# A change to a kernel

A Trainium2 kernel in Tile. Each change is traced through the code before it is run; then its result is given, and at the end why.

## The inputs

From the reference program:

~~~python
D_MODEL = 1024
BATCH = 1
SEQ = 1024
DEPTH = 1
MLA_HEADS = 8
MLA_Q_LORA = 256
MLA_KV_LORA = 128
MLA_NOPE_DIM = 64
MLA_ROPE_DIM = 32
MLA_V_DIM = 64
ROPE_THETA = 10000.0
Q_BLOCK = 128
SC_DIM = 256
SC_WIDTH = 3
SSD_HEADS = 4
SSD_HEAD_DIM = 64
SSD_GROUPS = 2
SSD_STATE = 128
SSD_CONV_WIDTH = 4
SSD_CHUNK = 128
FFN_DIM = 2816
FFN_CONV_WIDTH = 3
NORM_EPS = 1e-6
MLA_QK_DIM = MLA_NOPE_DIM + MLA_ROPE_DIM
MLA_OUT = MLA_HEADS * MLA_V_DIM
SSD_DIM = SSD_HEADS * SSD_HEAD_DIM
SSD_CONV_DIM = SSD_DIM + 2 * SSD_GROUPS * SSD_STATE
SSD_IN = SSD_DIM + SSD_CONV_DIM + SSD_HEADS
IN_WIDTHS = (MLA_Q_LORA, MLA_KV_LORA, MLA_ROPE_DIM, SC_DIM, SC_DIM, SC_DIM, SSD_IN)
IN_SPLITS = tuple(int(v) for v in np.cumsum(IN_WIDTHS)[:-1])
D_IN = sum(IN_WIDTHS)
D_MIX = MLA_OUT + SC_DIM + SSD_DIM
kernel_name = "hybrid_mla_shortconv_ssd_convffn"
~~~

The reference program's inputs, by name, type and shape:

~~~text
x: float32 [1, 1024, 1024]
positions: int32 [1, 1024]
norm_mix_pre: float32 [1, 1024]
norm_mix_post: float32 [1, 1024]
norm_ffn_pre: float32 [1, 1024]
norm_ffn_post: float32 [1, 1024]
w_in: float32 [1, 1024, 2212]
mla_q_norm: float32 [1, 256]
mla_w_q_up: float32 [1, 256, 768]
mla_kv_norm: float32 [1, 128]
mla_w_kv_up: float32 [1, 128, 1024]
sc_conv_w: float32 [1, 3, 256]
ssd_conv_w: float32 [1, 4, 768]
ssd_conv_b: float32 [1, 768]
ssd_dt_bias: float32 [1, 4]
ssd_a_log: float32 [1, 4]
ssd_d: float32 [1, 4]
ssd_norm: float32 [1, 256]
w_out: float32 [1, 1024, 1024]
ffn_w_up: float32 [1, 1024, 5632]
ffn_conv_w: float32 [1, 3, 5632]
ffn_conv_b: float32 [1, 5632]
ffn_w_down: float32 [1, 2816, 1024]
~~~

## The kernel

This version passes the check below. Parts that the changes do not touch are left out, as marked.

~~~python
import math
from contextlib import ExitStack
import concourse.bass as bass
import concourse.tile as tile
from concourse import mybir
from concourse._compat import with_exitstack
F32 = mybir.dt.float32
F32R = mybir.dt.float32r
BF16 = mybir.dt.bfloat16
I32 = mybir.dt.int32
AF = mybir.ActivationFunctionType
ALU = mybir.AluOpType
PSUM = bass.MemoryType.PSUM
DRAM = bass.MemoryType.DRAM
D = 1024
T = 1024
H = 8
# ... lines 18 to 21 left out
FFN = 2816
# ... lines 23 to 26 left out
NT = T // 128
NJ = FFN // 128
# ... lines 29 to 37 left out
def trunk(ctx: ExitStack, tc: tile.TileContext, x, xt, pos, cp, cst, amask, gains, wqkv, win, wqn, wqr, wkn,
          wv, wout, wup, wdn, out):
    nc = tc.nc
    pe, act, dve, pool, sp = nc.tensor, nc.scalar, nc.vector, nc.gpsimd, nc.sync
    def newpool(stack, name, bufs=1, **kw):
        if kw.get("space") is not DRAM:
            kw.setdefault("reuse_waits", "tile")
        return stack.enter_context(tc.tile_pool(name=name, bufs=bufs, **kw))
    const = newpool(ctx, "const")
    small = newpool(ctx, "small")
    wst = newpool(ctx, "wst")
# ... lines 49 to 61 left out
    def load_raw(src, w=1024):
        if more and more[2] % 3 == 2:
            raw = more[0].tile([128, 1024], F32, name="xraw")
        else:
            raw = wst.tile([128, 1024], F32, name="raw", bufs=2)
        if more:
            more[2] += 1
        sp.dma_start(out=raw[:, 0:w], in_=src)
        return raw
    more = []
    def split_w(raw, w=1024, eng=None):
        if more and more[1] % 4 == 3:
            hi = more[0].tile([128, 1024], F32R, name="xhi")
            lo = more[0].tile([128, 1024], F32R, name="xlo")
        else:
            hi = wst.tile([128, 1024], F32R, name="whi", bufs=3)
            lo = wst.tile([128, 1024], F32R, name="wlo", bufs=3)
# ... lines 79 to 81 left out
        (eng or pool).tensor_tensor(out=lo[:, 0:w], in0=raw[:, 0:w], in1=hi[:, 0:w].bitcast(F32), op=ALU.subtract)
        return hi, lo
    def load_w(src, w=1024):
        return split_w(load_raw(src, w), w)
    def mm3(ps, ah, al, bh, bl, start, stop):
        pe.matmul(ps, ah, bh, start=start, stop=False)
        pe.matmul(ps, ah, bl, start=False, stop=False)
        return pe.matmul(ps, al, bh, start=False, stop=stop)
    def rsqrt(sp_, v, n, tag, bufs=2):
# ... lines 91 to 102 left out
    def rsqrt_act(sp_, v, n, tag, bufs=2):
        y = sp_.tile([128, n], F32, name=tag + "_y", bufs=bufs)
        t = sp_.tile([128, n], F32, name=tag + "_t", bufs=bufs)
        act.activation(t, v, AF.Sqrt)
        dve.reciprocal(out=y, in_=t)
        dve.tensor_tensor(out=t, in0=y, in1=y, op=ALU.mult)
        dve.scalar_tensor_tensor(out=t, in0=t, scalar=-0.5, in1=v, op0=ALU.mult, op1=ALU.mult)
        dve.scalar_tensor_tensor(out=y, in0=t, scalar=1.5, in1=y, op0=ALU.add, op1=ALU.mult)
        return y
# ... lines 112 to 123 left out
    def bank(tag="sk"):
# ... lines 125 to 138 left out
    def mean_square(t):
        xk = st1.tile([128, D], F32, name="xk", bufs=4)
        junk = st1.tile([128, D], BF16, name="junk", bufs=1)
        sp.dma_start(out=xk, in_=x[t * 128:(t + 1) * 128, :])
        act.activation(junk, xk, AF.Square, accum_out=x_ss[:, t:t + 1])
# ... lines 144 to 163 left out
        act.activation(hs, ang, AF.Sin, scale=0.5)
# ... lines 165 to 167 left out
    with ExitStack() as g0:
        st = newpool(g0, "st0")
# ... lines 170 to 173 left out
        for _ in range(10):
# ... lines 175 to 218 left out
        sp.dma_start(out=dr, in_=sb)
        sp.dma_start(out=dst, in_=dr.rearrange("a b -> (a b)").partition_broadcast(dst.shape[0]))
    col_to_rows(rx, NT, small, rB, "rx")
    with ExitStack() as g2:
        st = newpool(g2, "st2")
# ... lines 224 to 229 left out
        sp.dma_start(out=rope_d, in_=tb)
        jk = st.tile([128, 256], BF16, name="jk")
# ... lines 232 to 235 left out
        v2 = st.tile([128, 2, NT], F32, name="v2")
# ... lines 237 to 251 left out
        for i in range(3):
            g = par("qn", i) if i < 2 else par("kvn")
            for hf in range(2):
# ... lines 255 to 260 left out
                dh, dl = qkvT[i][:, 0, ts], qkvT[i][:, 1, ts]
# ... lines 262 to 269 left out
        lo, hi = slice(0, 16), slice(16, 32)
        for a_, b_, op in ((lo, hi, ALU.subtract), (hi, lo, ALU.add)):
# ... lines 272 to 282 left out
        sp.dma_start(out=krope_d, in_=ks.bitcast(F32))
# ... lines 284 to 288 left out
    xp = newpool(a, "xp")
    xbc = [xp.tile([128, 2, T], F32, name=f"xbc{i}") for i in range(3)]
    marks = []
    def in_tile(src, after=None):
# ... lines 293 to 312 left out
    s_ = al.tile([128, 32], F32, name="s_")
    s2 = al.tile([128, 32], F32, name="s2")
# ... lines 315 to 342 left out
    sp.dma_start(out=acs_d.rearrange("c h l -> (c h) l"), in_=acr)
    for i in range(6):
        u = in_tile(win[i], last_sq if i == 2 else None)
        if i == 1:
            tc.add_manual_dep(first_tr.ins, marks[2].ins.name,
                              mybir.DependencyInfo(mybir.DependencyClass.NoSync, mybir.DependencyReason.DATA),
                              reason="the norms of c_q and c_kv take that long")
        acc = ut.tile([128, T], F32, name="acc", bufs=1)
        act.activation(acc, u, AF.Identity, scale=par("sdw", i * 4 + 3), bias=par("sdb", i))
# ... lines 352 to 356 left out
    with ExitStack() as g4:
        st = newpool(g4, "st4")
# ... lines 359 to 366 left out
        for hf in range(2):
            ts = slice(hf * 512, (hf + 1) * 512)
            pp = [bank(), bank()]
            for j in range(2):
                cs = slice(j * 128, (j + 1) * 128)
                for k in range(2):
                    mm3(pp[j], whv[:, k, cs], wlv[:, k, cs], qT[k][:, 0, ts], qT[k][:, 1, ts], k == 0, k == 1)
            for j in range(2):
                t1 = st.tile([128, 512], F32, name="t1", bufs=2)
                t2 = st.tile([128, 512], F32, name="t2", bufs=1)
# ... lines 377 to 381 left out
                dve.tensor_tensor(out=qr[:, 1, :], in0=t1, in1=qr[:, 0, :].bitcast(F32), op=ALU.subtract)
                sp.dma_start(out=qrope_d[j, :, :, ts], in_=qr.bitcast(F32))
    ss = ExitStack()
# ... lines 385 to 389 left out
    for c in range(NT):
        cs = slice(c * 128, (c + 1) * 128)
        aB = sd.tile([128, 4, 128], F32, name="aB", bufs=2)
        sp.dma_start(out=aB, in_=acs_d[c].rearrange("h l -> (h l)").partition_broadcast(128))
# ... lines 394 to 396 left out
        for h in range(4):
            dve.scalar_tensor_tensor(out=dg[:, h, :], in0=aB[:, h, :], scalar=acs[:, c * 4 + h:c * 4 + h + 1],
                                     in1=maskT, op0=ALU.subtract, op1=ALU.add)
        act.activation(dg, dg, AF.Exp)
        px = bank()
        for i in range(2):
            pe.transpose(px[:, i * 128:(i + 1) * 128], xs[:, i, cs], ident)
        for i in range(2):
            pe.transpose(px[:, 256 + i * 128:256 + (i + 1) * 128], Bm[:, i, cs], ident)
# ... lines 406 to 408 left out
        if c < NT - 1:
            bt = sd.tile([128, 256], F32, name="bt")
            act.copy(bt, px[:, 256:512])
            xe = sd.tile([128, 4, 64], F32, name="xe")
            dve.tensor_tensor(out=xe, in0=xd, in1=dg[:, :, 127:128].broadcast_to([128, 4, 64]), op=ALU.mult)
        psc = bank()
        for g in range(2):
            pe.matmul(psc[:, g * 128:(g + 1) * 128], Bm[:, g, cs], Cm[:, g, cs], start=True, stop=True)
        M = dg
        dve.tensor_tensor(out=M.rearrange("p (g r) l -> p g r l", g=2),
                          in0=psc[:, 0:256].rearrange("p (g l) -> p g l", g=2).unsqueeze(2).broadcast_to(
                              [128, 2, 2, 128]),
                          in1=dg.rearrange("p (g r) l -> p g r l", g=2), op=ALU.mult)
        if c > 0:
            Cd = sd.tile([128, 4, 128], F32, name="Cd")
            dve.tensor_tensor(out=Cd.rearrange("p (g r) l -> p g r l", g=2),
                              in0=Cm[:, :, cs].unsqueeze(2).broadcast_to([128, 2, 2, 128]),
                              in1=eB.rearrange("p (g r) l -> p g r l", g=2), op=ALU.mult)
        py = bank()
# ... lines 428 to 432 left out
        if c < NT - 1:
            pst = bank()
# ... lines 435 to 441 left out
            else:
                dve.tensor_tensor(out=new, in0=prev, in1=eB[:, :, 127:128].broadcast_to([128, 4, 64]), op=ALU.mult)
                dve.tensor_tensor(out=new, in0=new, in1=pv, op=ALU.add)
            prev = new
        for i in range(2):
            dve.scalar_tensor_tensor(out=yz[:, i, cs], in0=xs[:, i, cs], scalar=par("dsk", i),
                                     in1=py[:, i * 128:(i + 1) * 128], op0=ALU.mult, op1=ALU.add)
            dve.tensor_tensor(out=yz[:, i, cs], in0=yz[:, i, cs], in1=y[6 + i][:, cs], op=ALU.mult)
        sq = sd.tile([128, 2, 128], F32, name="sq")
        act.activation(sq, yz[:, :, cs], AF.Square)
        for i in range(2):
            pe.matmul(py[:, 256:258], sq[:, i, :], ones, start=i == 0, stop=i == 1)
        dve.tensor_scalar(out=vs[:, c:c + 1], in0=py[:, 256:257], scalar1=1.0 / 256, scalar2=EPS, op0=ALU.mult,
                          op1=ALU.add)
# ... lines 456 to 460 left out
    ss.close()
    for i in range(2):
# ... lines 463 to 465 left out
        acc = ut.tile([128, T], F32, name="acc", bufs=1)
        act.activation(acc, uc, AF.Copy, scale=par("scw", i * 3 + 2))
        taps(acc, uc, "scw", i, 3)
        ub = in_tile(win[10 + 3 * i])
        dve.tensor_tensor(out=y[4 + i], in0=acc, in1=ub, op=ALU.mult)
    a.close()
# ... lines 472 to 474 left out
    b = ExitStack()
    psb = newpool(b, "psb", bufs=2, space=PSUM)
    def sbank(tag):
        return psb.tile([128, 512], F32, name=tag, bufs={"po": 1, "pt": 3, "S": 4}[tag])
# ... lines 479 to 486 left out
    sp.dma_start(out=mstrip, in_=amask)
    for i in range(2):
        sp.dma_start(out=Kt[i][rope0[i]:rope0[i] + ROPE].bitcast(F32), in_=krope_d)
# ... lines 490 to 495 left out
    raw = load_raw(wv, 512)
    act.copy(wvb[0], raw[:, 0:512])
    pool.tensor_tensor(out=wvb[1], in0=raw[:, 0:512], in1=wvb[0].bitcast(F32), op=ALU.subtract)
    def values(q, V, g):
        t = 2 * g
        pv = sbank("pt")
        for u in range(2):
            ts = slice((t + u) * 128, (t + u + 1) * 128)
            ds = slice(q * 256, (q + 1) * 256)
# ... lines 505 to 507 left out
        act.copy(V[:, t:t + 2, :, 0:64], pvv)
        dve.tensor_tensor(out=V[:, t:t + 2, :, 64:128], in0=pvv, in1=V[:, t:t + 2, :, 0:64].bitcast(F32),
                          op=ALU.subtract)
# ... lines 511 to 516 left out
    def first_rows(K, hf, src):
        ts = slice(hf * 512, (hf + 1) * 512)
        act.copy(K[0:64, 0, ts], src[0:64, :])
        return dve.tensor_tensor(out=K[0:64, 1, ts], in0=src[0:64, :], in1=K[0:64, 0, ts].bitcast(F32),
                                 op=ALU.subtract)
    def project(pr):
        cs = slice(pr * 128, (pr + 1) * 128)
# ... lines 524 to 526 left out
        for hf in range(2):
            ts = slice(hf * 512, (hf + 1) * 512)
            pk = sbank("S")
            mm3(pk, wkh[:, cs], wkl[:, cs], kvT[:, 0, ts], kvT[:, 1, ts], True, True)
            if pr:
                act.copy(kst[:, ts], pk)
            else:
                first_rows(Kt[0], hf, pk)
                rest.append((kst, ts, pk))
        for hf in range(2):
            ts = slice(hf * 512, (hf + 1) * 512)
            pq_ = sbank("S")
            for k in range(2):
                mm3(pq_, wqh[:, k, cs], wql[:, k, cs], qT[k][:, 0, ts], qT[k][:, 1, ts], k == 0, k == 1)
            if pr:
                act.copy(qst[:, ts], pq_)
            else:
                last = first_rows(Qt[0], hf, pq_)
                rest.append((qst, ts, pq_))
        for dst, ts, ps in rest:
            (dve.tensor_copy if dst is qst else act.copy)(dst[64:128, ts], ps[64:128, :])
        stage[pr] = kst, qst
        return None if pr else last
    def prepare(h):
        pr, eo = divmod(h, 2)
        if eo == 0:
            last = project(pr)
        K, Q = Kt[eo], Qt[eo]
        rows = slice(eo * 64, eo * 64 + 64)
        for dst, src in ((K, stage[pr][0]), (Q, stage[pr][1])) if h else ():
            pool.tensor_copy(dst[rows, 0, :], src[rows, :])
            last = pool.tensor_tensor(out=dst[rows, 1, :], in0=src[rows, :], in1=dst[rows, 0, :].bitcast(F32),
                                      op=ALU.subtract)
        for j in range(2):
            r0 = rope0[eo] + 16 * j
            sp.dma_start(out=Q[r0:r0 + 16].bitcast(F32), in_=qrope_d[j, 16 * h:16 * (h + 1)])
        return last
    def a8(own):
        return own.tile([128, 4, 512], F32R, name="a8", bufs=3 if own is keep else 11)
    ysp = {}
    def split_y(tp, kh, own):
        ts = slice(tp * 256, (tp + 1) * 256)
        w_ = ysp[tp, kh] = a8(own)
        for k in range(4):
            act.copy(w_[:, k, 0:256], y[4 * kh + k][:, ts])
            dve.tensor_tensor(out=w_[:, k, 256:512], in0=y[4 * kh + k][:, ts], in1=w_[:, k, 0:256].bitcast(F32),
                              op=ALU.subtract)
    def scores(h, g):
# ... lines 575 to 578 left out
        for jj in range(2):
            j = 2 * g + jj
            n = (j + 1) * 128
            qs = slice(j * 128, (j + 1) * 128)
            p = wk_.tile([128, T], F32, name="P", bufs=7)
            first = n if n <= 512 else min(512, n - 256)
            for c, (c0, e_) in enumerate(((0, first), (first, n - first))[:1 + wide]):
                S = sbank("S")
                w = max(256, e_)
                last_score[0] = mm3(S[:, 0:w], Q[:, 0, qs], Q[:, 1, qs], K[:, 0, c0:c0 + w], K[:, 1, c0:c0 + w], True, True)
                dve.tensor_tensor_reduce(out=p[:, c0:c0 + e_], in0=S[:, 0:e_],
                                         in1=mstrip[:, T - n + c0:T - n + c0 + e_], scale=1.0, scalar=-3e38,
                                         op0=ALU.add, op1=ALU.max, accum_out=m[:, 2 * c + jj:2 * c + jj + 1])
            P.append(p)
# ... lines 593 to 596 left out
        for jj in range(2):
            j = 2 * g + jj
            n = (j + 1) * 128
            last_exp[0] = act.activation(P[jj][:, 0:n], P[jj][:, 0:n], AF.Exp, scale=SCALE, bias=m[:, jj:jj + 1],
                                         accum_out=lsum[:, h, j:j + 1])
        return P
    def transposed(P, g, kk):
        pt = sbank("pt")
        if kk == g:
# ... lines 606 to 610 left out
            sl = slice(128, 512)
            parts = ((2 * g, 256), (2 * g + 1, 0))
        else:
# ... lines 614 to 620 left out
            sl = slice(0, 512)
            parts = ((2 * kk, 0), (2 * kk + 1, 256))
        act.copy(pth[:, sl], pt[:, sl])
        dve.tensor_tensor(out=ptl[:, sl], in0=pt[:, sl], in1=pth[:, sl].bitcast(F32), op=ALU.subtract)
        return pth, ptl, parts
    def weighted(h, g, kk, V, pth, ptl, parts):
        last = orders[h == H - 1].index(g) % 2
        if not last and kk == 0:
            po[0] = sbank("po")
        o = po[0][:, (g % 2) * 256:(g % 2 + 1) * 256]
        for z, (kb, c0) in enumerate(parts):
            pe.matmul(o, V[:, kb, h % 4, :], pth[:, c0:c0 + 256], start=kk == 0 and z == 0, stop=False)
            pe.matmul(o, V[:, kb, h % 4, :], ptl[:, c0:c0 + 256], start=False, stop=kk == g and z == 1)
        if last and kk == g:
# ... lines 635 to 637 left out
            act.copy(tmp, po[0][64:128, :])
            dve.tensor_tensor(out=y[pr][eo * 64:eo * 64 + 64, G * 512:(G + 1) * 512], in0=po[0][0:64, :], in1=tmp,
                              op=ALU.add)
            if eo and G == (h < H - 1):
                normalise(pr)
    def normalise(pr):
        if pr == 3:
            raw = [load_raw(wout[k]) for k in (4, 5)]
            with tc.issue_after(prepared.ins):
                for k in (4, 5):
                    wk[k] = split_w(raw[k - 4])
# ... lines 649 to 657 left out
        rows_out[0] = sp.dma_start(out=ld.rearrange("a (j q) -> (a j) q", q=128), in_=lr)
        lB = wk_.tile([128, T], F32, name="lB")
        for eo in range(2):
            spread[0] = sp.dma_start(out=lB[eo * 64:(eo + 1) * 64, :], in_=ld[eo].partition_broadcast(64))
# ... lines 662 to 667 left out
    def drain(n):
        while len(queue) > n:
            weighted(*queue.pop(0))
    prepared = prepare(0)
    orders = (0, 1, 2, 3), (3, 2, 1, 0)
    steps = [(h, g) for h in range(H) for g in orders[h == H - 1]]
    ahead = [scores(*steps[i]) for i in range(1)]
    for i, (h, g) in enumerate(steps):
        if i % 4 == 0:
            if h % 4 == 0:
# ... lines 678 to 681 left out
                with tc.issue_after(last_score[0].ins):
# ... lines 683 to 686 left out
        if i + 1 < len(steps):
            ahead.append(scores(*steps[i + 1]))
        P = ahead.pop(0)
        for kk in range(g + 1):
            queue.append((h, g, kk, V, *transposed(P, g, kk)))
            drain(2)
    drain(0)
    b.close()
    ac = newpool(acts, "ac", bufs=11)
    more.extend((newpool(acts, "wx"), 2, 0))
    cpool = ExitStack()
    psc = newpool(cpool, "psc", space=PSUM)
    def cbank():
        return psc.tile([128, 512], F32, name="cb", bufs=6)
    x2_d = dram.tile([T, D], F32, name="x2_d")
    cw = ExitStack()
    split_y(1, 1, ac)
    split_y(3, 1, ac)
    with tc.issue_after(rows_out[0].ins), tc.issue_after(last_exp[0].ins):
        wk[6] = load_w(wout[6])
    with tc.issue_after(spread[0].ins):
# ... lines 708 to 710 left out
    ypool_s.close()
    rs_ = ExitStack()
# ... lines 713 to 715 left out
    gpost = cgp.tile([128, D], F32, name="gpost")
    sp.dma_start(out=gpost, in_=gains[0].partition_broadcast(128))
    cwk = newpool(cw, "cwk")
    gpre = cwk.tile([128, D], F32, name="gpre")
    sp.dma_start(out=gpre, in_=gains[1].partition_broadcast(128))
    ops = {"11": [a8(ac), a8(ac)], "21": [a8(ac), a8(ac)]}
    hrow = [None] * NT
    H0, H1 = slice(0, 512), slice(512, 1024)
    def put(nm, src, t):
        if nm not in ops:
            own = {"T2": (keep, keep), "22": (keep, ac)}.get(nm, (ac, ac))
            ops[nm] = [a8(o_) for o_ in own]
        ts = slice((t % 4) * 128, (t % 4 + 1) * 128)
        pt = psc.tile([128, 512], F32, name="tp", bufs=2)
        for q in range(4):
            pe.transpose(pt[:, q * 128:(q + 1) * 128], src[:, q * 128:(q + 1) * 128], ident)
        hA, hB = ops[nm]
        ptv = pt.rearrange("p (k t) -> p k t", k=4)
        act.copy(hA[:, :, ts], ptv)
        dve.tensor_tensor(out=hB[:, :, ts], in0=ptv, in1=hA[:, :, ts].bitcast(F32), op=ALU.subtract)
    def sum_put(nm, t, eng, late=False):
        h0, h1 = hrow[t - 4], hrow[t]
        if nm == "22":
            put(nm, h1[:, H1], t)
            return
        if nm == "T1":
            dst, a_, b_ = h1[:, H0], h1[:, H0], h0[:, H0]
        elif nm == "T2":
            dst, a_, b_ = h1[:, H0], h1[:, H1], h1[:, H0]
        elif nm == "T3":
            dst, a_, b_ = h0[:, H0], h1[:, H0], h0[:, H0]
        else:
            dst = cwk.tile([128, 512], F32, name="t4", bufs=2) if t < 6 else h0[:, H1]
            a_, b_ = h0[:, H1], h1[:, H0]
        eng.tensor_tensor(out=dst, in0=a_, in1=b_, op=ALU.subtract)
        if late:
            return dst
        put(nm, dst, t)
    korder = ((4, 5, 6, 7, 0, 1, 2, 3), (1, 2, 3, 0, 7, 6, 5, 4), (6, 5, 4, 7, 0, 1, 2, 3))
    def out_weights(g):
        r = {k: wk[k] for k in korder[g][:3 if g else 4]}
        for k in korder[g][len(r):]:
            r[k] = split_w(load_raw(wout[k]), eng=dve if k % 2 or not g else pool)
# ... lines 759 to 761 left out
    def out_products(g, grp, ws):
        po = [[cbank(), cbank()] for _ in grp]
        for ki, k in enumerate(korder[g]):
            wh, wl = ws[k]
            for i, t in enumerate(grp):
                w_ = ysp[t // 2, k // 4][:, k % 4, :]
                c0 = (t % 2) * 128
                for dh in range(2):
                    ds = slice(dh * 512, (dh + 1) * 512)
                    mm3(po[i][dh], w_[:, c0:c0 + 128], w_[:, 256 + c0:384 + c0], wh[:, ds], wl[:, ds], ki == 0, ki == 7)
        return po
    def load_x(grp):
        r = []
        for t in grp:
            for dh in range(2):
                xk = cxk.tile([128, 512], F32, name="xk", bufs=5)
                act.dma_start(out=xk, in_=x[t * 128:(t + 1) * 128, dh * 512:(dh + 1) * 512])
                r.append(xk)
        return r
    def norms(grp, po, xks):
        jk = cwk.tile([128, 512], BF16, name="jk2")
        n = len(grp)
        def mean(ss):
            v = cwk.tile([128, 3], F32, name="v1", bufs=2)
            dve.tensor_tensor(out=v[:, 0:n], in0=ss[:, 0:n, 0], in1=ss[:, 0:n, 1], op=ALU.add)
            dve.tensor_scalar(out=v[:, 0:n], in0=v[:, 0:n], scalar1=1.0 / D, scalar2=EPS, op0=ALU.mult, op1=ALU.add)
            return rsqrt_act(cwk, v[:, 0:n], n, f"rn{n}")
        ss1 = cwk.tile([128, 3, 2], F32, name="ss1", bufs=2)
        ss2 = cwk.tile([128, 3, 2], F32, name="ss2", bufs=2)
        for i, t in enumerate(grp):
            if t in (0, 4, 6, 7):
                m = cwk.tile([128, D], F32, name="mxa", bufs=2)
            elif t in (1, 5):
                m = cmr.tile([128, D], F32, name="mxb", bufs=2)
            else:
                m = cwk.tile([128, D], F32, name="mxc", bufs=2)
            hrow[t] = m
            for dh in range(2):
                ds = slice(dh * 512, (dh + 1) * 512)
                act.activation(jk, po[i][dh], AF.Square, accum_out=ss1[:, i, dh:dh + 1])
                dve.tensor_tensor(out=m[:, ds], in0=po[i][dh], in1=gpost[:, ds], op=ALU.mult)
        r1 = mean(ss1)
        for i, t in enumerate(grp):
            m = hrow[t]
            for dh in range(2):
                ds = slice(dh * 512, (dh + 1) * 512)
                dve.scalar_tensor_tensor(out=m[:, ds], in0=m[:, ds], scalar=r1[:, i:i + 1], in1=xks[2 * i + dh],
                                         op0=ALU.mult, op1=ALU.add)
                act.activation(jk, m[:, ds], AF.Square, accum_out=ss2[:, i, dh:dh + 1])
            act.dma_start(out=x2_d[t * 128:(t + 1) * 128, :], in_=m)
        r2 = mean(ss2)
        for c_ in (H0, H1):
            for i, t in enumerate(grp):
                m = hrow[t][:, c_]
                dve.scalar_tensor_tensor(out=m, in0=m, scalar=r2[:, i:i + 1], in1=gpre[:, c_], op0=ALU.mult,
                                         op1=ALU.mult)
                if t < 4:
                    put("11" if c_ is H0 else "21", m, t)
    grps = ((0, 1, 4), (5, 2, 3), (6, 7))
    with tc.issue_after(spread[0].ins), tc.issue_after(last_exp[0].ins):
        ws = out_weights(0)
    po = out_products(0, grps[0], ws)
    xks = load_x(grps[0])
    ws = out_weights(1)
    norms(grps[0], po, xks)
# ... lines 827 to 829 left out
    xks = load_x(grps[1])
# ... lines 831 to 834 left out
    norms(grps[1], po, xks)
# ... lines 836 to 841 left out
    xks = load_x(grps[2])
    g_d = dram.tile([NJ, 128, T], F32, name="g_d")
    NE = 3
    fr = ExitStack()
    def half(w, c):
        return [v_[:, c].rearrange("p (k c) -> p k c", k=4) for v_ in w]
    def first_weights(j, rg):
        ta = split_w(rg)
        return {"11": half(ta, H0), "12": half(ta, H1)}
    wts = [first_weights(j, load_raw(wup[j])) for j in range(NE)]
    norms(grps[2], po, xks)
    rs_.close()
    fa = newpool(fr, "fa", side="right")
    fb = newpool(fr, "fb", side="right")
    fu = newpool(fr, "fu", side="right")
    def sab_weights(w, rg, ru, eng):
        sab = fa.tile([128, 1024], F32, name="sab")
        eng.tensor_tensor(out=sab[:, H0], in0=ru[:, H0], in1=ru[:, H1], op=ALU.add)
        eng.tensor_tensor(out=sab[:, H1], in0=sab[:, H0], in1=rg[:, H0], op=ALU.subtract)
        tb = split_w(sab, eng=dve if w is wts[2] else pool)
        w.update({"S1": half(tb, H0), "S2": half(tb, H1)})
        return sab
    def scd_weights(w, rg, ru, sab=None):
        scd = fb.tile([128, 1024], F32, name="scd")
        if sab is None:
            dve.tensor_tensor(out=scd[:, H0], in0=ru[:, H0], in1=ru[:, H1], op=ALU.add)
            dve.tensor_tensor(out=scd[:, H1], in0=scd[:, H0], in1=rg[:, H0], op=ALU.subtract)
            sab = scd
        dve.tensor_tensor(out=scd[:, H0], in0=rg[:, H0], in1=ru[:, H0], op=ALU.subtract)
        dve.tensor_tensor(out=scd[:, H1], in0=rg[:, H1], in1=sab[:, H1], op=ALU.subtract)
        tc_ = split_w(scd, eng=dve if w is wts[2] else pool)
        dh_ = ft.tile([128, 512], F32R, name="a22h", bufs=2)
        dl_ = ft.tile([128, 512], F32R, name="a22l", bufs=2)
        act.copy(dh_, ru[:, H1])
        pool.tensor_tensor(out=dl_, in0=ru[:, H1], in1=dh_.bitcast(F32), op=ALU.subtract)
        w.update({"S3": half(tc_, H0), "S4": half(tc_, H1), "22": half((dh_, dl_), H0)})
    def product(ps, a_, b_, w, start, c=slice(0, 512)):
        wh, wl = w[a_]
        hA, hB = ops[b_]
        for k in range(4):
            for i, (l_, r_) in enumerate(((wh, hA), (wh, hB), (wl, hA))):
                pe.matmul(ps[:, c], l_[:, k, :], r_[:, k, c], start=start and k == 0 and i == 0,
                          stop=k == 3 and i == 2, skip_group_check=not start or c.stop - c.start < 512)
    def conv(dst, i, u):
        act.activation(dst, u, AF.Identity, scale=par("fcw", i * 3 + 2), bias=par("fcb", i))
        taps(dst, u, "fcw", i, 3)
    def pair_first(j, w, early):
        ug = fu.tile([128, T], F32, name="ug", bufs=3)
        b_ = cbank()
        product(b_, "11", "11", w, True)
        act.copy(ug[:, H0], b_)
        if not early:
            return ug, b_
        a_ = cbank()
        product(a_, "12", "21", w, True)
        dve.tensor_tensor(out=ug[:, H0], in0=a_, in1=ug[:, H0], op=ALU.add)
        return ug, b_
    def pair_s1(j, w, ug, b_, early):
        if j < NJ - 1:
            uu = ft.tile([128, T], F32, name="uu", bufs=3)
        else:
            uu = fu.tile([128, T], F32, name="ug", bufs=3)
        c_ = cbank()
        product(c_, "S1", "T1", w, True)
        act.copy(uu[:, H1], c_)
        if not early:
            pair_p2(w, ug)
        return c_, uu
    def pair_p2(w, ug):
        a_ = psc.tile([128, 512], F32, name="tp", bufs=2)
        product(a_, "12", "21", w, True)
        dve.tensor_tensor(out=ug[:, H0], in0=a_, in1=ug[:, H0], op=ALU.add)
    def pair_s2(j, w, ug, b_):
        product(b_, "S2", "T2", w, False)
        act.copy(ug[:, H1], b_)
    def pair_s3(w, b_, uu):
        product(b_, "S3", "T3", w, False)
        dve.tensor_tensor(out=uu[:, H1], in0=b_, in1=uu[:, H1], op=ALU.add)
    def pair_s4(j, w, ug, b_, c_, uu, s3=True):
        product(c_, "S4", "22", w, False)
        dve.tensor_tensor(out=ug[:, H1], in0=c_, in1=ug[:, H1], op=ALU.add)
        if s3:
# ... lines 924 to 932 stand in the diff
        act.activation(cg, cg, AF.Silu)
        conv(cu, NJ + j, uu)
        if j < NJ - 2:
            dve.tensor_tensor(out=uu, in0=cg, in1=cu, op=ALU.mult)
            sp.dma_start(out=g_d[j], in_=uu)
# ... lines 938 to 949 stand in the diff
    for j in range(NE):
        sab_weights(wts[j], *raws(j), pool if j < 2 else dve)
    for nm in ("T1", "T2", "22", "T3", "T4"):
        if nm == "T4":
            put("T4", t4, 4)
            put("T4", t5, 5)
        for t in (6, 7):
            sum_put(nm, t, dve)
    cb_ = []
    for c in (slice(0, 256), slice(256, 512)):
        if c.start:
            cw.close()
            fs = ExitStack()
            ft = newpool(fs, "ft")
        for j in range(NE):
            if c.start == 0:
                cb_.append(cbank())
            product(cb_[j], "S1", "T1", wts[j], c.start == 0, c)
        for j in range(NE):
            ug, b_ = fst[j]
            product(b_, "S2", "T2", wts[j], False, c)
            act.copy(ug[:, 512 + c.start:512 + c.stop], b_[:, c])
    cu_ = []
    for j in range(NE):
        uu = ft.tile([128, T], F32, name="uu", bufs=3)
        act.copy(uu[:, H1], cb_[j])
        cu_.append((cb_[j], uu))
    for j in range(NE):
        scd_weights(wts[j], *raws(j))
        pair_s4(j, wts[j], *fst[j], *cu_[j])
        if j:
            pair_end(j - 1, wts[j - 1], *fst[j - 1], *cu_[j - 1])
    def weights(j):
        rg, ru = raws(j)
# ... lines 984 to 1011 stand in the diff
        if j < NJ - 1:
            wts.append(weights(j + 1))
        if j == NJ - 1:
            cu_.append(pair_s1(j, wts[j], *fst[j], True))
            pair_s3(wts[j], fst[j][1], cu_[j][1])
        if j >= NE:
            pair_s4(j, wts[j], *fst[j], *cu_[j], j < NJ - 1)
        if j < NJ - 1:
# ... lines 1020 to 1188 stand in the diff
def _layout(i):
    import numpy as np
    f = np.float32
    L = {}
    x = np.asarray(i["x"])[0]
    L["x"] = x
    L["xt"] = x.T.reshape(KD, 128, T)
    L["pos"] = np.asarray(i["positions"])[0].reshape(NT, 128).T
    cp = np.zeros((128, NCP), f)
    def put(name, arr, at=0):
        c = _COLS[name] + at
        cp[:, c:c + arr.shape[1]] = arr
    def cols(v):
        return np.asarray(v).reshape(-1, 128).T
    put("gmix", cols(i["norm_mix_pre"][0]))
    for name, key, n, w in (("scw", "sc_conv_w", 2, 3), ("sdw", "ssd_conv_w", 6, 4), ("fcw", "ffn_conv_w", 44, 3)):
        put(name, np.asarray(i[key])[0].reshape(w, n, 128).transpose(2, 1, 0).reshape(128, n * w))
    put("sdb", cols(i["ssd_conv_b"][0]))
    put("fcb", cols(i["ffn_conv_b"][0]))
    put("qn", cols(i["mla_q_norm"][0]))
    put("kvn", cols(i["mla_kv_norm"][0]))
    put("sdn", cols(i["ssd_norm"][0]))
    put("dsk", cols(np.repeat(np.asarray(i["ssd_d"])[0], 64)))
    put("dtb", np.broadcast_to(np.asarray(i["ssd_dt_bias"])[0], (128, 4)))
    put("alog", np.broadcast_to(np.asarray(i["ssd_a_log"])[0], (128, 4)))
    inv = (1.0 / (10000.0 ** (np.arange(0, ROPE, 2, dtype=np.float64) / ROPE))).astype(f)
    put("invf", np.broadcast_to(inv, (128, 16)))
    L["cp"] = cp
    r = np.arange(128)
    low = r[:, None] > r[None, :]
    L["cst"] = np.concatenate([np.eye(128, dtype=f), np.where(low, 0.0, 1.0).astype(f),
                               np.where(low, NEG, 0.0).astype(f)], axis=1)
    L["amask"] = np.concatenate([np.zeros((128, T - 128), f), np.where(low.T, NEG, 0.0).astype(f)], axis=1)
    L["gains"] = np.stack([np.asarray(i[k])[0] for k in ("norm_mix_post", "norm_ffn_pre", "norm_ffn_post")])
    w = np.asarray(i["w_in"])[0]
    L["wqkv"] = np.concatenate([w[:, 0:416], w[:, 2208:2212]], axis=1).reshape(KD, 128, NQ)
    def ctile(m):
        k = m.shape[0] // 128
        return m.reshape(k, 128, m.shape[1]).transpose(1, 0, 2).reshape(128, k * m.shape[1])
    starts = [1440 + 128 * j for j in range(6)] + [1184, 1312]
    for j in range(2):
        starts += [672 + 128 * j, 928 + 128 * j, 416 + 128 * j]
    L["win"] = np.stack([ctile(w[:, s:s + 128]) for s in starts])
    wq = np.asarray(i["mla_w_q_up"])[0].reshape(256, H, QK)
    L["wqn"] = ctile(wq[:, :, :NOPE].reshape(256, 512))
    L["wqr"] = ctile(np.concatenate([wq[:, :, NOPE:NOPE + 16].reshape(256, 128),
                                     wq[:, :, NOPE + 16:].reshape(256, 128)], axis=1))
    wkv = np.asarray(i["mla_w_kv_up"])[0].reshape(128, H, NOPE + VD)
    L["wkn"] = wkv[:, :, :NOPE].reshape(128, 512)
    L["wv"] = wkv[:, :, NOPE:].reshape(128, 512)
    L["wout"] = np.asarray(i["w_out"])[0].reshape(8, 128, D)
    wu = np.asarray(i["ffn_w_up"])[0]
    L["wup"] = wu.reshape(KD, 128, 2 * NJ, 128).transpose(2, 1, 0, 3).reshape(2 * NJ, 128, 1024)
    L["wdn"] = np.asarray(i["ffn_w_down"])[0].reshape(NJ, 128, D)
    return {k: np.ascontiguousarray(L[k]) for k in _INS}
def kernel(**inputs):
# ... lines 1245 to 1250 left out
    o = nc.dram_tensor("out_0", (T, D), F32, kind="ExternalOutput").ap()
# ... lines 1252 to 1254 left out
    return r.results[0]["out_0"].reshape(1, T, D)
~~~

## The check

Each version is built for the chip and then run in the instruction-level simulator with its race detector on. The run must end, and the outputs must be finite and agree with the reference within bounds. A version can fail by a data race, a semaphore race, a deadlock, NaN or inf, wrong values, a read of memory that it has not written, or a refusal by the build. The simulator fills memory that was never written with NaN and refuses most reads of bytes that still belong to an earlier tile. Tile gives a tile its slot at its first write; tiles of one tag take their slots in the order in which the code first writes them, while other ready work may be reordered; a deadlock over slots is found when the kernel is built.

## Change 1, to the kernel above

~~~diff
--- before.py
+++ after.py
@@ -924,9 +924,9 @@
             pair_s3(w, b_, uu)
     def pair_end(j, w, ug, b_, c_, uu):
         product(b_, "22", "T4", w, False)
-        copied[0] = act.copy(uu[:, H0], b_)
         if j == NJ - 1:
             return
+        act.copy(uu[:, H0], b_)
         gate(j, ug, uu, ft.tile([128, T], F32, name="cg"), ft.tile([128, T], F32, name="cu"))
     def gate(j, ug, uu, cg, cu):
         conv(cg, j, ug)
@@ -938,12 +938,7 @@
         else:
             dve.tensor_tensor(out=ug, in0=cg, in1=cu, op=ALU.mult)
             late_g.append((j, ug))
-    copied = [None]
     late_g = []
-    def write_late(after):
-        j, g = late_g.pop(0)
-        with tc.issue_after(after.ins):
-            sp.dma_start(out=g_d[j], in_=g)
     def raws(j):
         return load_raw(wup[j]), load_raw(wup[NJ + j])
     fst = [pair_first(j, wts[j], True) for j in range(NE)]
@@ -984,28 +979,6 @@
         w = first_weights(j, rg)
         scd_weights(w, rg, ru, sab_weights(w, rg, ru, dve))
         return w
-    nst = 0
-    last_split = [None, None, None]
-    def operands(g, w):
-        nonlocal nst
-        if nst % 7 >= 3:
-            hi = dk.tile([128, 1024], F32R, name="oh", bufs=4)
-            lo = dk.tile([128, 1024], F32R, name="ol", bufs=4)
-        else:
-            hi = wst.tile([128, 1024], F32R, name="whi", bufs=3)
-            lo = wst.tile([128, 1024], F32R, name="wlo", bufs=3)
-        nst += 1
-        act.copy(hi[:, H0], g)
-        last_split[1] = dve.tensor_tensor(out=lo[:, H0], in0=g, in1=hi[:, H0].bitcast(F32), op=ALU.subtract)
-        last_split[0] = act.copy(hi[:, H1], w)
-        last_split[2] = pool.tensor_tensor(out=lo[:, H1], in0=w, in1=hi[:, H1].bitcast(F32), op=ALU.subtract)
-        return hi, lo
-    def queued(really=True):
-        stack = ExitStack()
-        if really:
-            for i_ in list(last_split):
-                stack.enter_context(tc.issue_after(i_.ins))
-        return stack
     for j in range(NE - 1, NJ):
         if j >= NE:
             pair_s2(j, wts[j], *fst[j])
@@ -1020,169 +993,232 @@
             fst.append(pair_first(j + 1, wts[j + 1], j == NJ - 2))
         if j < NJ - 2:
             cu_.append(pair_s1(j + 1, wts[j + 1], *fst[j + 1], False))
-        if j == NJ - 1:
-            ready = operands(load_raw(g_d[0])[:, H0], load_raw(wdn[0])[:, H0])
         pair_end(j, wts[j], *fst[j], *cu_[j])
-    last_pair = (NJ - 1, fst[-1][0], cu_[-1][1], fa.tile([128, T], F32, name="sab"), fb.tile([128, T], F32, name="scd"))
-    cpool.close()
+    last = (NJ - 1, fst[-1][0], cu_[-1][1])
+    cgs = [fa.tile([128, T], F32, name="sab"), fb.tile([128, T], F32, name="scd")]
+    b_last = fst[-1][1]
     fs.close()
+    by_hand = ExitStack()
+    by_hand.enter_context(tc.manual_schedule(engines={pe.engine, act.engine, dve.engine}))
+    SUB, ADD = ALU.subtract, ALU.add
+    def low(eng, lo, src, hi):
+        eng.tensor_tensor(out=lo, in0=src, in1=hi.bitcast(F32), op=ALU.subtract)
+    def ew(eng, dst, a_, b_, op):
+        eng.tensor_tensor(out=dst, in0=a_, in1=b_, op=op)
     acts.close()
     more.clear()
     ds_ = ExitStack()
-    psd = newpool(ds_, "psd", bufs=4, space=PSUM)
-    st_ = newpool(ds_, "st", bufs=4)
-    w2_ = newpool(ds_, "w2", bufs=4)
-    gw = newpool(ds_, "gw", bufs=4)
+    dka = newpool(ds_, "dka", bufs=2)
+    xp = {i: newpool(ds_, f"x{i}p", bufs=6) for i in (3, 4, 2, 1)}
     ab = newpool(ds_, "ab")
-    dk = newpool(ds_, "dk")
+    dkb = newpool(ds_, "dkb")
     acc = [ab.tile([128, D], F32, name=f"acc{t}") for t in range(NT)]
-    ssd_ = dk.tile([128, NT, 2], F32, name="ssd")
-    def tok(ps, t, o, start, stop, more_=False):
+    X = {}
+    def load_x(i, p_):
+        x_ = X[i, p_] = xp[i].tile([128, 1024], F32, name=f"x{i}")
+        r_, c_ = 2 * p_ + (i in (2, 4)), H1 if i > 2 else H0
+        sp.dma_start(out=x_[:, H0], in_=g_d[r_][:, c_])
+        return sp.dma_start(out=x_[:, H1], in_=wdn[r_][:, H0 if i < 3 else H1])
+    def store_late(ld_):
+        j, g = late_g.pop(0)
+        with tc.issue_after(ld_.ins):
+            sp.dma_start(out=g_d[j], in_=g)
+    nsplit = 0
+    def slot(extra=None):
+        nonlocal nsplit
+        if extra is not None:
+            return [xp[extra].tile([128, 1024], F32, name=f"x{extra}").bitcast(F32R) for _ in range(2)]
+        i = nsplit % 6
+        nsplit += 1
+        if i < 3:
+            return wst.tile([128, 1024], F32R, name="whi", bufs=3), wst.tile([128, 1024], F32R, name="wlo", bufs=3)
+        pl = dka if i < 5 else dkb
+        return pl.tile([128, 1024], F32R, name="oh"), pl.tile([128, 1024], F32R, name="ol")
+    def split(src, extra=None):
+        o = slot(extra)
+        act.copy(o[0], src)
+        low(dve, o[1], src, o[0])
+        return o
+    O = {}
+    def s1t1(p_):
+        y_ = X["s", p_] = wst.tile([128, 1024], F32, name="raw", bufs=2)
+        ew(dve, y_[:, H0], X[3, p_][:, H0], X[4, p_][:, H0], ADD)
+        ew(dve, y_[:, H1], X[3, p_][:, H1], X[1, p_][:, H1], SUB)
+    def s3t3(p_):
+        ew(dve, X[3, p_][:, H0], X[1, p_][:, H0], X[3, p_][:, H0], SUB)
+        ew(dve, X[3, p_][:, H1], X[4, p_][:, H1], X[3, p_][:, H1], SUB)
+    def s2t2(p_):
+        ew(dve, X[1, p_][:, H0], X[4, p_][:, H0], X[3, p_][:, H0], SUB)
+        ew(dve, X[1, p_][:, H1], X[1, p_][:, H1], X[3, p_][:, H1], ADD)
+    def s4t4(p_):
+        ew(dve, X[2, p_], X[2, p_], X[1, p_], SUB)
+    SRC = {"P2": ((2, 0), (2, 0)), "P1": ((1, 0), (1, 0)), "P5": (("s", 1), ("s", 1)), "P6": ((1, 1), (1, 1)),
+           "P7": ((3, 1), (3, 1)), "P3": ((2, 1), (4, 0)), "P4": ((4, 0), (2, 1))}
+    SUMS = {"P5": s1t1, "P7": s3t3, "P6": s2t2, "P3": s4t4}
+    def tok(ps, t, ol, or_, start, stop, more_):
         ts = slice(t * 128, (t + 1) * 128)
-        hi, lo = o
-        for i, (l_, r_) in enumerate(((hi, hi), (hi, lo), (lo, hi))):
+        for i, (l_, r_) in enumerate(((ol[0], or_[0]), (ol[0], or_[1]), (ol[1], or_[0]))):
             pe.matmul(ps[t], l_[:, ts], r_[:, H1], start=start and i == 0, stop=stop and i == 2,
                       skip_group_check=more_)
+    chunks = (range(0, 5), range(5, 11))
+    steps = []
+    for ch in chunks:
+        ps_ = list(ch)
+        a0, z0 = ps_[0], ps_[-1]
+        steps += [("c", "P2", p_) for p_ in ps_] + [("b", "P1", p_) for p_ in ps_]
+        for p_ in ps_:
+            two = [("c", "P5", p_), ("b", "P6", p_)]
+            steps += two[::-1] if p_ == z0 else two
+        steps += [("b", "P7", p_) for p_ in ps_]
+        if ch is chunks[-1]:
+            steps += [("c", "P3", p_) for p_ in ps_]
+        else:
+            for p_ in ps_:
+                steps += [("c", "P3", p_), ("b", "P4", p_)]
+    at = {(q_, p_): k for k, (_, q_, p_) in enumerate(steps)}
+    n0 = len(chunks[0])
+    units = []
+    for k, (_, q_, p_) in enumerate(steps):
+        for s_ in SRC[q_]:
+            u_ = s_ + (p_,)
+            if u_ not in [v[0] for v in units]:
+                units.append((u_, k))
+    before = {}
+    def do(k, f, *a_):
+        before.setdefault(max(k, 0), []).append((f, a_))
+    for ci, ch in enumerate(chunks):
+        k0 = at["P2", ch[0]]
+        n = len(ch)
+        for i, p_ in enumerate(ch):
+            lead = k0 + 3 * i + (2 if ci == 0 else -4)
+            do(lead, s1t1, p_)
+            do(lead + 1, s3t3, p_)
+            do(max(lead + 2, at["P1", p_] - 3), s2t2, p_)
+            do(at["P7", ch[0]] + (i if ci else 2 * i) - 1, s4t4, p_)
+    LEAD = 4
+    if True:
+        for i in (2, 1):
+            for p_ in chunks[0]:
+                ld_ = load_x(i, p_)
+        store_late(ld_)
+        for p_ in chunks[0]:
+            load_x(3, p_)
+            load_x(4, p_)
+    nu = 0
+    fin = None
+    xk = {}
+    def prepare_to(k):
+        nonlocal nu
+        while nu < len(units) and units[nu][1] <= k + (LEAD if units[nu][1] < at["P3", chunks[-1][0]] else 7):
+            (i, v, p_), k_ = units[nu]
+            extra = None
+            if k_ >= at["P3", chunks[-1][0]]:
+                m = nu - (len(units) - 12)
+                extra = 1 if m < 3 else 3 if m < 6 else None
+            O[i, v, p_] = split(X[i, p_], extra)
+            nu += 1
+            if p_ in chunks[0]:
+                q_ = p_ + n0
+                if (i, v) in ((1, 1), (2, 1), (3, 1), (4, 0)):
+                    load_x(i, q_)
+                    if p_ == chunks[0][-1] and q_ + 1 in chunks[1]:
+                        load_x(i, q_ + 1)
     def gather(ps, t, row, c, copy):
         dst = acc[row + t][:, c]
         if copy:
             act.copy(dst, ps[t])
         else:
-            dve.tensor_tensor(out=dst, in0=ps[t], in1=dst, op=ALU.add)
-    def squares(t, dh):
+            ew(dve, dst, ps[t], dst, ADD)
+    def squares(t, c):
         jk = fin.tile([128, 512], BF16, name="fjk")
-        act.activation(jk, acc[t][:, dh], AF.Square, accum_out=ssd_[:, t, dh is H1:(dh is H1) + 1])
-        pool.tensor_tensor(out=acc[t][:, dh], in0=acc[t][:, dh], in1=gfin[:, dh], op=ALU.mult)
+        act.activation(jk, acc[t][:, c], AF.Square, accum_out=ssd_[:, t, c is H1:(c is H1) + 1])
+    def gained(t, c):
+        ew(dve, acc[t][:, c], acc[t][:, c], gfin[:, c], ALU.mult)
     def load_x2(t):
-        xk = fin.tile([128, D], F32, name="fx", bufs=4)
-        sp.dma_start(out=xk, in_=x2_d[t * 128:(t + 1) * 128, :])
-        return xk
-    def final(ts, xks):
-        n = len(ts)
-        sl = slice(ts[0], ts[0] + n)
-        v = dk.tile([128, 4], F32, name="fv", bufs=2)[:, 0:n]
-        dve.tensor_tensor(out=v, in0=ssd_[:, sl, 0], in1=ssd_[:, sl, 1], op=ALU.add)
+        xk[t] = fin.tile([128, D], F32, name="fx", bufs=3)
+        sp.dma_start(out=xk[t], in_=x2_d[t * 128:(t + 1) * 128, :])
+    def scales(t, n=1):
+        v = fin.tile([128, 4], F32, name="fv", bufs=2)[:, 0:n]
+        ew(dve, v, ssd_[:, t:t + n, 0], ssd_[:, t:t + n, 1], ADD)
         dve.tensor_scalar(out=v, in0=v, scalar1=1.0 / D, scalar2=EPS, op0=ALU.mult, op1=ALU.add)
-        r = rsqrt_act(dk, v, n, f"fr{n}")
-        for i, t in enumerate(ts):
-            for c in (H1, H0):
-                if c is H1 and t in (4, 5):
-                    act.activation(acc[t][:, c], acc[t][:, c], AF.Copy, scale=r[:, i:i + 1])
-                    pool.tensor_tensor(out=acc[t][:, c], in0=acc[t][:, c], in1=xks[i][:, c], op=ALU.add)
-                else:
-                    dve.scalar_tensor_tensor(out=acc[t][:, c], in0=acc[t][:, c], scalar=r[:, i:i + 1],
-                                             in1=xks[i][:, c], op0=ALU.mult, op1=ALU.add)
-                (act if c is H0 else sp).dma_start(out=out[t * 128:(t + 1) * 128, c], in_=acc[t][:, c])
-    def run(ps, src, start, row, c, copy, ready=()):
-        n = len(src)
-        for i, gw in enumerate(src):
-            o = ready[i] if i < len(ready) else operands(*gw)
-            if i == 2 and len(ready) and copied:
-                tc.add_manual_dep(copied.pop().ins, last_split[0].ins.name,
-                                  mybir.DependencyInfo(mybir.DependencyClass.NoSync, mybir.DependencyReason.DATA),
-                                  reason="the first operands come before the end of the up projection")
-            for t in range(4):
-                tok(ps, t, o, start and i == 0, i == n - 1, not start)
-        if row is not None:
-            gathers(ps, row, c, copy)
-    def gathers(ps, row, c, copy):
+        return rsqrt_act(fin, v, n, f"fr{n}")
+    def finish(t, r, cs):
+        for c in cs:
+            dve.scalar_tensor_tensor(out=acc[t][:, c], in0=acc[t][:, c], scalar=r, in1=xk[t][:, c], op0=ALU.mult,
+                                     op1=ALU.add)
+            (act if c is H0 else sp).dma_start(out=out[t * 128:(t + 1) * 128, c], in_=acc[t][:, c])
+    prepare_to(-2)
+    act.copy(last[2][:, H0], b_last)
+    cpool.close()
+    psb_ = newpool(ds_, "psb", bufs=4, space=PSUM)
+    psc_ = newpool(ds_, "psc", bufs=4, space=PSUM)
+    bank = {}
+    for k, (bk_, q_, p_) in enumerate(steps):
+        ci = p_ >= n0
+        ch = chunks[ci]
+        for f, a_ in before.get(k, ()):
+            f(*a_)
+        prepare_to(k)
+        first = (p_ == ch[0]) and q_ in ("P2", "P1", "P5")
+        if first:
+            pool_ = psb_ if bk_ == "b" else psc_
+            bank[bk_] = [pool_.tile([128, 512], F32, name="p" + bk_) for _ in range(4)]
+        ps = bank[bk_]
+        stop = p_ == ch[-1]
+        (i, v), (i2, v2) = SRC[q_]
         for t in range(4):
-            gather(ps, t, row, c, copy)
-    def ew(eng, dst, a_, b_, op):
-        eng.tensor_tensor(out=dst, in0=a_, in1=b_, op=op)
-    def load_pairs(ch):
-        g1, w1, g2, w2 = {}, {}, {}, {}
-        for p_ in ch:
-            for r_, nm in ((g1, "g1"), (g2, "g2"), (w1, "w1"), (w2, "w2")):
-                r_[p_] = (w2_ if nm == "w2" else gw).tile([128, 1024], F32, name=nm)
-        for p_ in ch:
-            sp.dma_start(out=g1[p_], in_=g_d[2 * p_])
-            ld_ = sp.dma_start(out=w1[p_], in_=wdn[2 * p_])
-        if late_g:
-            write_late(ld_)
-        for p_ in ch:
-            sp.dma_start(out=g2[p_], in_=g_d[2 * p_ + 1])
-            ld_ = sp.dma_start(out=w2[p_], in_=wdn[2 * p_ + 1])
-        return g1, w1, g2, w2, ld_
-    def four(tag):
-        return [psd.tile([128, 512], F32, name=tag) for _ in range(4)]
-    SUB, ADD = ALU.subtract, ALU.add
-    chunks = (range(0, 3), range(3, 7), range(7, 11))
-    nxt = load_pairs(chunks[0])
-    for ci, ch in enumerate(chunks):
-        g1, w1, g2, w2, ld_ = nxt
-        first, last = ci == 0, ci == len(chunks) - 1
-        b_ = four("pb")
-        run(b_, [(g1[p_][:, H0], w1[p_][:, H0]) for p_ in ch], True, 0, H0, first,
-            [ready] if first else ())
-        for p_ in ch:
-            ew(pool, g1[p_][:, H1], g1[p_][:, H0], g1[p_][:, H1], SUB)
-            ew(dve, w1[p_][:, H1], w2[p_][:, H1], w1[p_][:, H1], SUB)
-        run(four("pc"), [(g2[p_][:, H0], w2[p_][:, H0]) for p_ in ch], True, 0, H0, False)
-        if last:
-            sp.dma_start(out=gfin, in_=gains[2].partition_broadcast(128))
-            for t in range(4):
-                squares(t, H0)
-        c_ = four("pc")
-        s2, t2 = {}, {}
-        for p_ in ch:
-            s2[p_] = st_.tile([128, 512], F32, name="s2")
-            t2[p_] = st_.tile([128, 512], F32, name="t2")
-            with queued(first and p_ == ch[0]):
-                ew(dve, s2[p_], g2[p_][:, H1], g1[p_][:, H1], SUB)
-                ew(dve, t2[p_], w1[p_][:, H1], w1[p_][:, H0], ADD)
-                o6 = operands(s2[p_], t2[p_])
-            ew(dve, g1[p_][:, H0], s2[p_], g1[p_][:, H0], ADD)
-            ew(dve, w1[p_][:, H0], w2[p_][:, H1], t2[p_], SUB)
-            o5 = operands(g1[p_][:, H0], w1[p_][:, H0])
-            for ps, o in ((b_, o6), (c_, o5))[::-1 if p_ == ch[-1] else 1]:
+            tok(ps, t, O[i, v, p_], O[i2, v2, p_], first, stop, q_ not in ("P2", "P1", "P5"))
+        if stop:
+            for row, c in {"P2": ((0, H0),), "P1": ((0, H0),), "P6": ((0, H1),), "P5": ((4, H1),), "P7": ((4, H1),),
+                           "P3": ((0, H1),), "P4": ((4, H0),)}[q_]:
                 for t in range(4):
-                    tok(ps, t, o, ps is c_ and p_ == ch[0], p_ == ch[-1], ps is b_)
-        for t in range(4):
-            gather(c_, t, 4, H1, first)
-        for t in range(4):
-            gather(b_, t, 0, H1, first)
-        src = []
-        for p_ in ch:
-            with queued():
-                ew(dve, g2[p_][:, H0], g2[p_][:, H0], s2[p_], SUB)
-            src.append((g2[p_][:, H0], w2[p_][:, H1]))
-        run(c_, src, False, 0, H1, False)
-        if last:
-            xks = [load_x2(t) for t in range(4)]
-            for t in range(4):
-                squares(t, H1)
-        run(b_, [(g1[p_][:, H1], w1[p_][:, H1]) for p_ in ch], False, 4, H1, False)
-        if first:
-            with queued():
-                gate(*last_pair)
-            write_late(ld_)
+                    gather(ps, t, row, c, not ci and q_ in ("P2", "P6", "P5", "P4"))
+        if not ci and q_ == "P7" and p_ == ch[0]:
+            gate(*last, *cgs)
+            ld_ = sp.dma_start(out=g_d[NJ - 1], in_=late_g.pop(0)[1])
             fr.close()
             fin = newpool(ds_, "fin")
             gfin = fin.tile([128, D], F32, name="gfin")
-        src = []
+            sp.dma_start(out=gfin, in_=gains[2].partition_broadcast(128))
+            ssd_ = fin.tile([128, NT, 2], F32, name="ssd")
+        if ci:
+            n = len(ch)
+            if q_ == "P6" and p_ == ch[0]:
+                for t in range(4):
+                    squares(t, H0)
+            if q_ == "P6" and p_ in ch[1:5]:
+                gained(p_ - ch[1], H0)
+            if q_ == "P3" and p_ == ch[0]:
+                for t in range(4):
+                    squares(4 + t, H1)
+                for t in range(3):
+                    load_x2(t)
+            if q_ == "P3" and p_ in ch[1:5]:
+                gained(4 + p_ - ch[1], H1)
+    ps = bank["b"]
+    for t in range(4):
+        squares(t, H1)
+    ch = chunks[-1]
+    for t in range(4):
         for p_ in ch:
-            with queued():
-                ew(dve, w2[p_][:, H0], w2[p_][:, H0], t2[p_], SUB)
-            src.append((g2[p_][:, H1], w2[p_][:, H0]))
-        if not last:
-            nxt = load_pairs(chunks[ci + 1])
-            run(b_, src, False, 4, H0, first)
-            continue
-        held = [operands(*s) for s in src]
-        final(range(4), xks)
-        xks = [load_x2(t) for t in range(4, 8)]
-        for t in range(4):
-            squares(4 + t, H1)
-        for t in range(4):
-            for i, o in enumerate(held):
-                tok(b_, t, o, False, i == len(held) - 1, True)
-            gather(b_, t, 4, H0, False)
-            squares(4 + t, H0)
-            if t == 1:
-                final([4, 5], xks[0:2])
-            elif t > 1:
-                final([4 + t], [xks[t]])
+            tok(ps, t, O[4, 0, p_], O[2, 1, p_], False, p_ == ch[-1], True)
+        if t == 0:
+            r = scales(0, 4)
+            for u in range(4):
+                gained(u, H1)
+                finish(u, r[:, u:u + 1], (H0, H1))
+                if u < 1:
+                    load_x2(3)
+            for u in (4, 5):
+                load_x2(u)
+        gather(ps, t, 4, H0, False)
+        squares(4 + t, H0)
+        gained(4 + t, H0)
+        r = scales(4 + t)
+        finish(4 + t, r, (H1, H0))
+        if t < 2:
+            load_x2(6 + t)
+    by_hand.close()
     ds_.close()
 _INS = ("x", "xt", "pos", "cp", "cst", "amask", "gains", "wqkv", "win", "wqn", "wqr", "wkn", "wv", "wout",
         "wup", "wdn")
~~~

### Trace

1. The diff, hunk by hunk.
   - `pair_end`: `copied` goes, and the last pair returns before its copy of `b_`.
   - `write_late`, `operands` and `queued` go.
   - The down projection is rewritten under `tc.manual_schedule(engines={pe, act, dve})`. It has pools `dka` (2), `x1p` to `x4p` (6 each), `ab` and `dkb` (1), tags `x1` to `x4`, `oh`, `ol`, `whi`, `wlo` and `raw`, and two PSUM pools of 4 banks. A table `steps`, a dictionary `before` of sums and `prepare_to(k)` give the order. At the tail, P4 of the second chunk runs token by token.

2. PSUM. The last copy `act.copy(last[2][:, H0], b_last)` stands before `cpool.close()`. `psb_` and `psc_` then take 4 + 4 banks of one [128, 512] fp32 each, which is 8 of 8. In each chunk P2 opens bank set c, P1 opens b and P5 reopens c. P2's gathers stand before P5's first write, so set c is reused after its readers. This closes.

3. Step numbers. Chunk 0 has pairs 0 to 4: P2 at 0-4, P1 at 5-9, P5/P6 at 10-19 (the last two swapped, so P6 of pair 4 is 18 and P5 is 19), P7 at 20-24, P3/P4 at 25-34. Chunk 1 has pairs 5 to 10: P2 at 35-40, P1 at 41-46, P5/P6 at 47-58, P7 at 59-64, P3 at 65-70.

4. Do the six rotating operand slots suffice (3 in `wst`, 2 in `dka`, 1 in `dkb`)? With LEAD 4, a middle step holds five one-source units. At step 25 the units up to step 29 are P3 of pairs 0, 1 and 2, which is 2 + 2 + 2 = 6. At step 27 pair 3's two units take the slots of pair 0, whose last reader is P4 at step 26, already emitted. The first six units start the rotation with no such wait. The rotation closes.

5. DRAM. Pair 10 reads rows 20 and 21 of `g_d`. Row 20 is stored by `store_late`, emitted before the chunk 1 loads. Row 21 is stored after `gate` at step 20. Its readers `load_x(2, 10)` and `load_x(4, 10)` follow the units (2,1,4) and (4,0,4), due at step 33 and prepared at step 29. The writes precede the reads in code, so Tile tracks them.

6. Are sources summed before they are split? For chunk 0, `lead` is 3i + 2. `s1t1` runs at 2, 5, 8, 11, 14, and P5's units are prepared at 6, 8, 10, 12, 15. `s1t1` of pair 2 at step 8 reuses the `raw` slot of pair 0, split at 6. That is in order.
   `s2t2` runs at max(lead + 2, P1 - 3), which is 4, 7, 10, 13, 16. P6 stands at 11, 13, 15, 17, 18, so its units are prepared at 7, 9, 11, 13, 14. Pair 3: sum at 13, and `before` runs ahead of `prepare_to(13)`. Pair 4: `prepare_to(14)` splits `X[1, 4]` because 18 <= 14 + 4, but `s2t2(4)` stands at 16. The operand of P6 for pair 4 is therefore taken from the raw `g` and `w` halves instead of S2 and T2. Nothing splits it again, since `O[1, 1, 4]` is set once. The result would be finite and wrong in the gathers that use b. In chunk 1 pair 10 has its sum at 48 and its split at 53, which is in order.

7. The `s4t4` sums of chunk 0 run at 19 + 2i, and P3's units are prepared at 21 + 2i. These are in order. Chunk 1 runs `s4t4` at 59 + i - 1, which is 58 to 63 for pairs 5 to 10.

8. The extra operand slots. The last 12 units are P3's of chunk 1. Indices m = 0, 1, 2 take two `x1` tiles each, six in all, and m = 3, 4, 5 take `x3`. When are they emitted? `prepare_to` walks the units in order and holds P7's to LEAD 4. P7's last unit, due at 64, passes at k = 60. In that same call the limit for P3 becomes 67, so m = 0 to 5 are emitted before the matmuls of step 60.

9. Which `x1` slots are free there? The pool has 6. Loads for chunk 1 bring pairs 5 to 10 (pair 10 comes with pair 9, `q_ + 1 in chunks[1]`), so all six slots are occupied. The last reader of each is `ew(dve, X[2, p_], X[2, p_], X[1, p_], SUB)`. By step 60 it has been emitted for pairs 5, 6 and 7 only; pairs 8, 9 and 10 come at 61, 62 and 63. Three slots can be freed.
   m = 0 takes two: `o[0]` by the ACT copy, `o[1]` by the DVE subtraction. m = 1 takes the third for `o[0]`, and its `low(dve, o[1], ...)` needs a fourth, the slot of `X[1, 8]`.

10. Can `s4t4(8)` go first? It is a DVE instruction later in the code, and DVE is in the `manual_schedule` set, which by its name and use keeps the written order. The subtraction of m = 1 waits for the release of `X[1, 8]`, and that release waits for a DVE instruction behind the subtraction. The Trainium skill page on VectorE describes one in-order engine and offers no way past the head. m = 2 would need two more such slots. This is a cycle over slots.

11. The `x3` extras: the last readers of `X[3, p]` are P7's splits, all emitted ahead of them, so that tag closes. The tail's `fx` tag has 3 buffers: tokens 0-2 are loaded first, and token 3 is loaded after `finish(0)`. That order closes.

12. Weighing. Two faults stand. The split of `X[1, 4]` before its sum gives wrong values on any run that ends. The `x1` slot cycle at step 60 stops the build's scheduling before any value is computed, given that the manual schedule holds DVE to code order. The slot cycle would be met first; if DVE were free to reorder, wrong values would remain. The forecast is a deadlock over slots.

Verdict before the run: it deadlocks (chance of passing: 3 in 100).

### Result

The version deadlocked.

~~~text
DeadlockException: Deadlock detected!
Tile fx_9776 (needed by I-9777, InstDMACopy from kernel.py::1139) is waiting for a slot of tag 'fx' (without tag= or offset=, a tile's tag is its name) of pool 'fin' (bufs=3); all of that tag's slots are held by fx_9661, fx_9663, fx_9665.
Tile raw_9083 (needed by I-9084, InstTensorTensor from kernel.py::1007) is waiting for a slot of tag 'raw' (without tag= or offset=, a tile's tag is its name) of pool 'wst' (bufs=2); all of that tag's slots are held by raw_8965, raw_9022.
Tile oh_9208 (needed by I-9210, InstTensorCopy from kernel.py::1039) is waiting for a slot of tag 'oh' (without tag= or offset=, a tile's tag is its name) of pool 'dkb' (bufs=1); all of that tag's slots are held by oh_9086.
If the tiles on a line above must be live at the same time, raise bufs= for their tag or give some of them another tag.
  line 1288, in kernel: with tile.TileContext(nc) as tc:
~~~

## Trying a fix

The message has `raw_9083`, written by an `ew` (I-9084), waiting while `raw_8965` and `raw_9022` hold both `raw` slots of `wst`. The line `lead = k0 + 3 * i + (2 if ci == 0 else -4)` puts chunk 1's `s1t1` of pairs 5, 6 and 7 at steps 31, 34 and 37. P5 of pair 5 stands at 47, so its split, the reader that frees the first slot, is emitted at 43, behind the waiting sum on the ordered DVE. The `oh` and `fx` lines likely follow from that stall. Each sum must be placed between the split of the pair two before and its own split. Counting back from P5 and P6 does this without more SBUF, and also cures step 6's late `s2t2(4)`. Steps 9 and 10's `x1` cycle needs `s4t4` earlier.

~~~diff
--- before.py
+++ after.py
@@ -1091,9 +1091,9 @@
         n = len(ch)
         for i, p_ in enumerate(ch):
-            lead = k0 + 3 * i + (2 if ci == 0 else -4)
+            lead = min(at["P5", p_], at["P6", p_]) - 6
             do(lead, s1t1, p_)
             do(lead + 1, s3t3, p_)
-            do(max(lead + 2, at["P1", p_] - 3), s2t2, p_)
-            do(at["P7", ch[0]] + (i if ci else 2 * i) - 1, s4t4, p_)
+            do(lead + 2, s2t2, p_)
+            do(at["P7", ch[0]] + (i - 3 if ci else 2 * i) - 1, s4t4, p_)
     LEAD = 4
     if True:
~~~

`s1t1` now stands at 4 to 12 and 41 to 51 in twos. Pair 7's sum at 45 follows pair 5's split at 43, and pair 10's at 51 follows pair 8's at 49. `s2t2` stands at 6 to 14 and 43 to 53, after P1's splits and before P6's. `s4t4` of chunk 1 ends at 60, ahead of the extra `x1` tiles. No space is added. The SBUF total with `fin`, and orders inside left-out lines such as `taps`, remain the risk. Chance of passing: 69 in 100.

The patched version passed the check.

The run confirms that the three placements together build and give right values in the simulator; the version was not run on a chip. It cures the `raw` cycle by moving sums, without a new slot or edge, and keeps the whole rewrite. Chunk 1's early sums give up some lead over their splits. The try's "Each sum" is too wide: only `s1t1` takes a `raw` slot. The sums of `s2t2` move because `lead` moves: `lead + 2` is above `at["P1", p_] - 3` for every pair, so dropping that `max` changes nothing, and `s2t2` must still follow `s1t1`, which reads `X[1, p_]` before `s2t2` writes over it. The `s4t4` move was not run apart from the rest, so the run does not show that it is needed.

## Why change 1 failed

On an engine kept in code order, an instruction that takes a slot again must stand after the last reader of the tile it replaces, if that reader is on the same engine. The rule comes from the message and the code. Before the change the down projection kept the sums `s2` and `t2` in the pool `st`, with `bufs=4` for chunks of at most four pairs, wrote the other sums in place, and had no `manual_schedule` to hold DVE.

On a chip. The build stops while the instructions are being ordered, so no program exists and nothing reaches a chip.

The trace in hindsight. The forecast was right, but by a wrong cause: steps 8 to 10 built it on the `x1` slots at step 60, and the message names other tags.

Step 6 tested `raw` reuse for chunk 0 only, and so missed pair 7.

Step 12 is false where it says "Two faults stand" and lets the `x1` cycle stop the build. The `raw` cycle is a third fault and comes at step 37, before step 60.

The `x1` cycle recounts correctly, but no message shows it. The patched version has chunk 1's `s4t4` at steps 55 to 60, so it lacks that cycle. The early split of `X[1, 4]`, at 14 against a sum at 16, also recounts; its values were not run. In the patched version the sum is at 14 too, and `before` runs ahead of `prepare_to(14)`. Step 11 holds: the `fx` order closes, and that line of the message is likely only a consequence.

To carry over. When a hand-kept engine order takes tiles from a small rotating tag, check in every chunk, not only the first, that the instruction taking a slot again stands after the last reader of the tile it replaces, where that reader is on the same engine. A reader on another engine may stand later in the code, as long as it does not itself wait for that instruction or for something behind it.
